# Two chained networks: latent attention, experts, convolution, state-space, dilated attention

A Trainium2 kernel in raw Bass, and a series of changes to it. Each change is traced through the code, then its result is given.

Each engine is a `Lane` whose operations and waits are recorded as items and later replayed onto the engine, and a `Mark` is a count on a semaphore that another lane can wait for. ACT, DVE and Pool wait by default for the last operation counted on their own `done` before the next one. SP streams weights into six `ring` slots, PE multiplies into eight PSUM banks, and the stages share one SBUF `arena`. In `moe`, block 0 handles two experts per trip with `cap` rows each, and an overflow loop under a flag handles the remaining blocks one expert at a time. Expert outputs go to `y_rows` in DRAM, from which Pool gathers each token's two rows for the weighted sum.

## The inputs

The reference program's inputs, by name, type and shape:

~~~text
x: float32 [1, 256, 1024]
c: float32 [1, 1024]
ctx: float32 [1, 256, 1024]
c_ctx: float32 [1024]
w_mod: float32 [2, 1024, 6144]
b_mod: float32 [2, 6144]
norm_mix_g: float32 [2, 1024]
norm_ffn_g: float32 [2, 1024]
mla_w_dq: float32 [1, 1024, 512]
mla_g_q: float32 [1, 512]
mla_w_uq: float32 [1, 512, 1536]
mla_w_dkv: float32 [1, 1024, 320]
mla_g_kv: float32 [1, 256]
mla_w_ukv: float32 [1, 256, 2048]
mla_w_o: float32 [1, 1024, 1024]
conv_w_in: float32 [1, 1024, 3072]
conv_w: float32 [1, 3, 1024]
conv_w_out: float32 [1, 1024, 1024]
gqa_w_qkv: float32 [0, 1024, 4096]
gqa_q_norm_g: float32 [0, 128]
gqa_k_norm_g: float32 [0, 128]
gqa_w_o: float32 [0, 2048, 1024]
moe_w_group: float32 [2, 1024, 4]
moe_b_group: float32 [2, 4]
moe_w_expert: float32 [2, 1024, 32]
moe_b_expert: float32 [2, 32]
moe_w_gate: float32 [2, 32, 1024, 512]
moe_w_up: float32 [2, 32, 1024, 512]
moe_w_down: float32 [2, 32, 512, 1024]
final_norm_g: float32 [1024]
a_norm_2: float32 [1, 1024]
ssm_w_in_2: float32 [1, 1024, 6176]
ssm_conv_w_2: float32 [1, 4, 4096]
ssm_conv_b_2: float32 [1, 4096]
ssm_dt_bias_2: float32 [1, 32]
ssm_a_log_2: float32 [1, 32]
ssm_d_2: float32 [1, 32]
ssm_norm_2: float32 [1, 2048]
ssm_w_out_2: float32 [1, 2048, 1024]
kv_norm_2: float32 [1024]
w_kv_2: float32 [1024, 1536]
b_norm_2: float32 [1, 1024]
att_w_q_2: float32 [1, 1024, 3072]
att_w_o_2: float32 [1, 1024, 1024]
ffn_norm_2: float32 [2, 1024]
ffn_w_up_2: float32 [2, 1024, 5632]
ffn_conv_w_2: float32 [2, 3, 5632]
ffn_w_down_2: float32 [2, 2816, 1024]
final_norm_2: float32 [1024]
~~~

## The kernel

This version passes the check below. Parts that the changes do not touch are left out, as marked.

~~~python
from contextlib import ExitStack
import numpy as np
import concourse.bass as bass
from concourse import mybir
from concourse.alu_op_type import AluOpType as ALU
F32 = mybir.dt.float32
I32 = mybir.dt.int32
U32 = mybir.dt.uint32
ACT = mybir.ActivationFunctionType
AX = mybir.AxisListType
P = 128
BANK = 512
SLOT = 4096
RING = 6
D = 1024
KD = D // P
SEQ = 256
CTX = 256
N_MOD = 6
GRID_W = 64
MLA_HEADS = 8
MLA_NOPE = 128
MLA_ROPE = 64
MLA_V = 128
MLA_Q_LORA = 512
MLA_KV_LORA = 256
ROPE_THETA = 10000.0
NORM_EPS = 1e-6
GROUPS = 4
PER_GROUP = 8
EXPERTS = GROUPS * PER_GROUP
FF = 512
KF = FF // P
CONV_W = 3
D_INNER = 2048
HEAD_P = 64
HEADS = D_INNER // HEAD_P
SSM_G = 8
STATE = 128
HG = HEADS // SSM_G
SSM_CONV = 4
CHUNK = 128
GATED_EPS = 1e-5
PATTERNS = ((128, 1), (512, 4), (2048, 16))
N_PAT = len(PATTERNS)
ATT_HEADS = 8
ATT_KV = 2
ATT_D = 128
ROPE_DIM = ATT_D // 4
ROPE_THETA_2 = 500000.0
FFN = 2816
KFF = FFN // P
FFN_CONV = 3
CAP = (96, 80)
NEG = -1e30
BIG = 3.0e38
def column_layout():
    parts = [("cond", (KD, 2)), ("b_mod", (2, N_MOD * KD)), ("norm_mix", (2, KD)), ("norm_ffn", (2, KD)),
             ("g_q", (MLA_Q_LORA // P,)), ("g_kv", (MLA_KV_LORA // P,)), ("conv_w", (KD, CONV_W)),
             ("final_1", (KD,)), ("a_norm", (KD,)), ("ssm_conv_w", (32, SSM_CONV)), ("ssm_conv_b", (32,)),
             ("ssm_norm", (16,)), ("kv_norm", (KD,)), ("b_norm", (KD,)), ("ffn_norm", (2, KD)),
             ("ffn_conv_w", (2, 2 * KFF, FFN_CONV)), ("final_2", (KD,)), ("token", (4,))]
    at, out = 0, {}
    for name, shape in parts:
        out[name] = (at, shape)
        at += int(np.prod(shape))
    return out, at
# ... lines 68 to 75 left out
MATS = ["ident", "ones_1024", "ones_512", "ones_256", "ones", "before", "upto"]
def att_keys(qt):
    return (qt + 1) * P
class Counter:
    def __init__(self, sem, step=1):
        self.sem, self.step, self.n, self.base, self.per, self.loop = sem, step, 0, 0, 0, None
    def raised(self, loop):
        self.enter(loop)
        self.n += self.step
        return Mark(self, self.n, self.loop)
    def enter(self, loop):
        if self.loop is not loop:
            assert loop is not None
            self.loop, self.base, self.n = loop, self.n, 0
            loop.counters.append(self)
    def now(self):
        return Mark(self, self.n, self.loop)
class Mark:
    def __init__(self, counter, off, loop, frame=None):
        self.counter, self.off, self.loop = counter, off, loop
    def value(self, index, shift):
        if self.loop is None:
            return self.off
# ... lines 99 to 104 left out
class Later:
    mark = None
    def set(self, mark):
        self.mark = mark
class Loop:
    def __init__(self, shape):
        self.shape, self.trips = shape, int(np.prod(shape))
        self.counters, self.frames = [], {}
class Lane:
    def __init__(self, program, name, sem):
        self.program, self.name, self.items, self.done = program, name, [], Counter(sem)
        self.in_order = name in ("act", "dve", "pool")
        self.waited = {}
    def wait(self, *marks):
        for m in marks:
            if m is None:
                continue
            if isinstance(m, Later):
                self.items.append(("wait", m, -1))
                continue
            key = (m.counter, m.loop)
            if m.off <= self.waited.get(key, 0):
                continue
            self.waited[key] = m.off
            self.items.append(("wait", m, 0))
    def do(self, fn, *marks, inc=None, mark=True, loose=False):
        self.wait(*marks)
        if self.in_order and not loose:
            self.wait(self.done.now())
        counter = (inc or self.done) if mark else None
        self.items.append(("op", fn, counter))
        return counter.raised(self.program.loop) if counter else None
    def chain(self, fn, *marks, inc=None):
        return self.do(fn, *marks, self.done.now(), inc=inc)
    def replay(self, engine, items=None, index=None, indices=None):
        for item in (self.items if items is None else items):
            kind = item[0]
            if kind == "wait":
                mark = item[1].mark if isinstance(item[1], Later) else item[1]
                here = index if mark.loop is not None and mark.loop is self.running else None
                value = mark.value(here, item[2])
                if isinstance(value, int) and value <= 0:
                    continue
                engine.wait_ge(mark.counter.sem, value)
            elif kind == "op":
                got = item[1](engine, indices)
                if item[2] is not None:
                    got.then_inc(item[2].sem, item[2].step)
            elif kind == "loop":
                _, loop, body = item
                outer, self.running = self.running, loop
                if len(loop.shape) == 1:
                    with engine.Fori(0, loop.shape[0], 1) as i:
                        self.replay(engine, body, i, (i,))
                else:
                    with engine.Fori(0, loop.shape[0], 1) as a:
                        with engine.Fori(0, loop.shape[1], 1) as b:
                            self.replay(engine, body, a * loop.shape[1] + b, (a, b))
                self.running = outer
            elif kind == "if":
                _, flag, body = item
                self.flag = value = engine.value_load(flag, min_val=0, max_val=4096)
                with engine.If(value > 0):
                    self.replay(engine, body)
            elif kind == "either":
                _, yes, no, counter = item
                with engine.If(self.flag > 0):
                    yes(engine).then_inc(counter.sem, counter.step)
                with engine.Else():
                    no(engine).then_inc(counter.sem, counter.step)
    def either(self, yes, no, *marks, inc):
        self.wait(*marks, self.done.now())
        self.items.append(("either", yes, no, inc))
        return inc.raised(self.program.loop)
    running = None
    flag = None
class Program:
    def __init__(self, nc, ctx):
        self.nc, self.ctx, self.loop = nc, ctx, None
        self.pe, self.act, self.dve, self.pool, self.sp = (
            Lane(self, n, self.semaphore("done_" + n)) for n in ("pe", "act", "dve", "pool", "sp"))
        self.lanes = [self.pe, self.act, self.dve, self.pool, self.sp]
        self.bank_at = 0
        self.bank_free = [[] for _ in range(8)]
    def semaphore(self, name):
        return self.ctx.enter_context(self.nc.semaphore(name))
    def counter(self, name, step=16):
        return Counter(self.semaphore(name), step)
# ... lines 193 to 203 left out
    def loop_begin(self, *shape):
        assert self.loop is None
        self.loop = Loop(shape)
        self.outer = [lane.items for lane in self.lanes]
        for lane in self.lanes:
            lane.items, lane.waited = [], {}
            if lane.in_order:
                lane.last = Later()
                lane.wait(lane.last)
        return self.loop
    def loop_end(self):
        loop, self.loop = self.loop, None
        for lane in self.lanes:
            if lane.in_order:
                lane.last.set(lane.done.now())
        for c in loop.counters:
            loop.frames[c] = (c.base, c.n)
            c.per, c.n, c.loop = c.n, c.base + c.n * loop.trips, None
        for lane, items in zip(self.lanes, self.outer):
            body, lane.items, lane.waited = lane.items, items, {}
            if body:
                items.append(("loop", loop, body))
    def branch_begin(self, name):
        self.saved = [(lane.items, lane.done, lane.waited) for lane in self.lanes]
        for lane in self.lanes:
            lane.items, lane.waited = [], {}
            lane.done = Counter(self.semaphore(name + "_" + lane.name))
    def branch_end(self, flag):
        for lane, (items, done, waited) in zip(self.lanes, self.saved):
            body, lane.items, lane.done, lane.waited = lane.items, items, done, waited
            items.append(("if", flag, body))
class Ring:
    def __init__(self, g):
        self.g = g
        nc = g.nc
        self.slots = [g.ctx.enter_context(nc.sbuf_tensor(f"ring_{i}", [P, SLOT], F32)) for i in range(RING)]
        self.landed = [g.counter(f"landed_{i}") for i in range(RING)]
        self.free = g.counter("ring_free", 1)
        self.total, self.loop, self.here = 0, None, 0
    def load(self, *pieces):
        g = self.g
        if g.loop is not self.loop:
# ... lines 246 to 253 left out
        if number >= RING:
            g.sp.items.append(("wait", Mark(self.free, off, g.loop), 0))
        views = []
        for shape, first, source, *part in pieces:
# ... lines 258 to 267 left out
class Arena:
    def __init__(self, tensor, size):
        self.tensor, self.size, self.at = tensor, size, 0
    def take(self, *shape):
# ... lines 272 to 278 left out
        return view
def along(ap, n):
    return ap.unsqueeze(len(ap.shape)).broadcast_to([*ap.shape, n])
def across(ap, n, dim=1):
    shape = list(ap.shape)
    return ap.unsqueeze(dim).broadcast_to([*shape[:dim], n, *shape[dim:]])
class Kernel:
    def __init__(self, nc, ctx, a, stop=None):
        self.nc, self.a, self.stop = nc, a, stop
        self.g = g = Program(nc, ctx)
        self.pe, self.act, self.dve, self.pool, self.sp = g.lanes
        self.ring = Ring(g)
        def sb(name, shape, dt=F32):
            return ctx.enter_context(nc.sbuf_tensor(name, shape, dt))
        self.sb = sb
        self.psum = [ctx.enter_context(nc.psum_tensor(f"bank_{i}", [P, BANK], F32)) for i in range(8)]
        self.layout, ncol = column_layout()
        self.row_at, nrow = row_layout()
        self.cols, self.rows = sb("cols", [P, ncol]), sb("rows", [P, nrow])
        self.mats = sb("mats", [P, len(MATS), P])
        self.X = sb("residual", [P, KD, SEQ + CTX])
        self.A = sb("normed", [P, KD, SEQ + CTX])
        self.rstd = sb("rstd", [P, SEQ + CTX])
        self.mod = sb("mod", [P, 2, N_MOD * KD, 2])
        self.gain = sb("gain", [P, 2, 2, KD, 2])
        self.arena_size = 17600
        self.arena_tensor = sb("arena", [P, self.arena_size])
        self.loads = g.counter("loads")
# ... lines 307 to 316 left out
    def mat(self, name):
        return self.mats[:, MATS.index(name), :]
    def stage(self):
        self.g.meet()
        return Arena(self.arena_tensor, self.arena_size)
    def fetch(self, out, source, *marks):
        return self.act.do(lambda e, i: e.dma_start(out, source), *marks, inc=self.loads)
    def mm(self, out, lhsT, rhs, start, stop, mark=False, inc=None, wait=(), shared=False):
        return self.pe.do(lambda e, i: e.matmul(out, lhsT, rhs, start=start, stop=stop, skip_group_check=shared),
                          *wait, inc=inc, mark=mark)
    def product(self, out, lhs, rhs, n_k, last=None, wait=()):
        self.pe.wait(*wait)
        for k in range(n_k):
            end = k == n_k - 1
            m = self.mm(out, lhs(k), rhs(k), k == 0, end, mark=end, inc=last if end else None)
        return m
    def turn(self, out, in_, rows=P, mark=False, wait=()):
        return self.pe.do(lambda e, i: e.transpose(out, in_, self.mats[0:rows, 0, 0:rows]), *wait, mark=mark)
    def tt(self, lane, out, a, b, op, *marks, chain=False):
        f = lane.chain if chain else lane.do
        return f(lambda e, i: e.tensor_tensor(out, a, b, op), *marks)
    def ts(self, lane, out, a, s1, s2, op0, op1, *marks, chain=False):
        f = lane.chain if chain else lane.do
        if s2 is None:
            return f(lambda e, i: e.tensor_scalar(out, a, s1, None, op0), *marks)
        return f(lambda e, i: e.tensor_scalar(out, a, s1, s2, op0, op1), *marks)
    def stt(self, out, a, s, b, op0, op1, *marks, chain=False):
        f = self.dve.chain if chain else self.dve.do
        return f(lambda e, i: e.scalar_tensor_tensor(out, a, s, b, op0, op1), *marks)
    def fn(self, out, a, func, *marks, bias=0.0, scale=1.0, total=None, chain=False):
        f = self.act.chain if chain else self.act.do
        return f(lambda e, i: e.activation(out, a, func, bias=bias, scale=scale, accum_out=total), *marks)
    def copy(self, lane, out, a, *marks, chain=False):
        f = lane.chain if chain else lane.do
        if lane is self.act:
            return f(lambda e, i: e.activation(out, a, ACT.Copy), *marks)
        return f(lambda e, i: e.tensor_copy(out, a), *marks)
# ... lines 354 to 382 left out
    def simple_norm(self, gain, dst=None, T=SEQ):
        dst = self.A if dst is None else dst
        stat = self.mean_square(self.X, KD, T, D, NORM_EPS, dst)
        return self.scaled(dst, self.X, gain, T, KD, stat)
    def weights(self, source, n_k, first, n):
        w = source.rearrange("(k p) n -> p k n", p=P)[:, :, first:first + n]
        (view,), mark = self.ring.load(((n_k, n), 0, lambda i: w))
        return view, mark
    def linear(self, source, n_k, n_out, rhs, T, evac, *marks, width=512):
        for first in range(0, n_out, width):
            w, landed = self.weights(source, n_k, first, min(width, n_out - first))
            tiles = min(width, n_out - first) // P
            for t in range(tiles):
                b = self.g.bank()
                out = self.psum[b][:, 0:T]
                m = self.product(out, lambda k: w[:, k, t * P:(t + 1) * P], rhs, n_k,
                                 last=self.ring.free if t == tiles - 1 else None, wait=(landed, *marks))
                self.g.bank_free[b] = [evac(first // P + t, out, m)]
    def add_gated(self, layer, j):
        def evac(m, out, mark):
            for c in range(out.shape[1] // SEQ):
                cols = slice(c * SEQ, (c + 1) * SEQ)
                last = self.stt(self.X[:, m, cols], out[:, cols], self.mod[:, layer, j * KD + m, c:c + 1],
                                self.X[:, m, cols], ALU.mult, ALU.add, mark)
            return last
        return evac
    def add_plain(self, m, out, mark):
        return self.tt(self.dve, self.X[:, m, 0:SEQ], out, self.X[:, m, 0:SEQ], ALU.add, mark)
    def start(self):
        a = self.a
        self.g.loaded = self.fetch(self.cols[:, :], a["cols"])
        self.fetch(self.rows[:, :], a["rows"].partition_broadcast(P) if len(a["rows"].shape) == 1
                   else a["rows"].broadcast_to([P, a["rows"].shape[1]]))
        self.fetch(self.mats[:, :, :], a["mats"])
        self.fetch(self.X[:, :, 0:SEQ], a["xT"].rearrange("(k p) t -> p k t", p=P))
        m = self.fetch(self.X[:, :, SEQ:SEQ + CTX], a["ctxT"].rearrange("(k p) t -> p k t", p=P))
        for lane in (self.pe, self.act, self.dve, self.pool):
            lane.wait(m)
        cond = self.col("cond")
        self.silu_cond = self.sb("silu_cond", [P, KD, 2])
        self.cond_mark = self.fn(self.silu_cond[:, :, :], cond, ACT.Silu)
    def modulation(self, layer):
        b = self.g.bank()
        n_tiles = N_MOD * KD
        out = self.psum[b][:, 0:2 * n_tiles].rearrange("p (m c) -> p m c", c=2)
        for first in range(0, N_MOD * D, 512):
            w, landed = self.weights(self.a["w_mod"][layer], KD, first, 512)
            for t in range(4):
                m = self.product(out[:, first // P + t, :], lambda k: w[:, k, t * P:(t + 1) * P],
                                 lambda k: self.silu_cond[:, k, :], KD, last=self.ring.free if t == 3 else None,
                                 wait=(landed, self.cond_mark))
        mod = self.mod[:, layer, :, :]
        m = self.tt(self.dve, mod, out, along(self.col("b_mod")[:, layer, :], 2), ALU.add, m)
        self.g.bank_free[b] = [m]
        for which, (j, norm) in enumerate(((1, "norm_mix"), (4, "norm_ffn"))):
            self.stt(self.gain[:, layer, which, :, :], mod[:, j * KD:(j + 1) * KD, :], 1.0,
                     along(self.col(norm)[:, layer, :], 2), ALU.add, ALU.mult, m)
        self.act.wait(m)
    def mla(self):
        g, a, T = self.g, self.a, SEQ + CTX
        ar = self.stage()
        CQ = ar.take(4, T)
        ar.at = 0
        score_buf = [ar.take(BANK) for _ in range(4)]
        CKV, KPE, QN, QR = ar.take(2, T), ar.take(2, T), ar.take(MLA_HEADS, T), ar.take(MLA_HEADS // 2, T)
        V, KN, PT = ar.take(4, MLA_HEADS * P), ar.take(2, T), ar.take(4, SEQ)
        PTC = ar.take(2, CTX)
# ... lines 450 to 499 left out
        wq = a["mla_w_uq"][0].rearrange("(k p) (h c) -> p k h c", p=P, c=hw)
        q_marks = []
        for c in range(2):
            pieces = []
            heads = slice(4 * c, 4 * c + 4)
            for k in range(4):
                pieces.append(((4, 768), 0, lambda i, k=k, heads=heads: wq[:, k, heads, 0:MLA_NOPE],
                               lambda v, k=k: v[:, k, 0:512].rearrange("p (h c) -> p h c", h=4)))
                pieces.append(((4, 768), 0, lambda i, k=k, heads=heads: wq[:, k, heads, MLA_NOPE:hw],
                               lambda v, k=k: v[:, k, 512:768].rearrange("p (h c) -> p h c", h=4)))
            (w, *_), landed = self.ring.load(*pieces)
            for t in range(6):
                b = g.bank()
                out = self.psum[b][:, :]
                end = self.product(out, lambda k: w[:, k, t * P:(t + 1) * P], lambda k: CQ[:, k, :], 4,
                                   last=self.ring.free if t == 5 else None, wait=(landed, done))
                dst = QN[:, 4 * c + t, :] if t < 4 else QR[:, 2 * c + t - 4, :]
                m = self.fn(dst, out, ACT.Copy, end, scale=scale)
# ... lines 518 to 520 left out
                q_marks.append(m)
        self.pe.wait(self.act.done.now(), self.dve.done.now())
        wkv = a["mla_w_ukv"][0].rearrange("(k p) n -> p k n", p=P)
        (w,), landed = self.ring.load(((2, 2 * MLA_HEADS * P), 0, lambda i: wkv))
# ... lines 525 to 532 left out
        OT = self.A
# ... lines 534 to 536 left out
        def scores(h):
            b = g.bank()
            kn = KN[:, h % 2, :]
            end = self.product(self.psum[b][:, :], lambda k: w_heads[:, k, h, 0, :], lambda k: CKV[:, k, :], 2,
                               last=self.ring.free if h == MLA_HEADS - 1 else None)
            m = self.copy(self.dve, kn, self.psum[b][:, :], end, kn_free[h % 2])
            g.bank_free[b] = [m]
            self.pe.wait(m)
            probs = []
            for q in range(T // P):
                lat = q < SEQ // P
                keys = slice(0, T) if lat else slice(SEQ, T)
                n = T if lat else CTX
                if q != 3:
                    b = g.bank()
                at = 0 if q != 3 else CTX
                out = self.psum[b][:, at:at + n]
                self.mm(out, QN[:, h, q * P:(q + 1) * P], kn[:, keys], True, False)
                end = self.mm(out, QR[:, h // 2, q * P:(q + 1) * P], KPE[:, h % 2, keys], False, True, mark=True)
                probs.append((q, b, out, n, end))
            kn_free[h % 2] = end
            return probs
        def softmax(probs):
            marks = []
            for q, b, out, n, e1 in probs:
                e1 = e1 if q < 2 else probs[3][4]
                buf = score_buf[q][:, 0:n]
                top, total, inv = small[:, 0, q:q + 1], small[:, 1, q:q + 1], small[:, 2, q:q + 1]
                m = self.dve.do(lambda e, i, o=top, s=out: e.tensor_reduce(o, s, AX.X, ALU.max, negate=True),
                                e1, self.act.done.now())
                m = self.fn(buf, out, ACT.Exp, m, score_free[q], bias=top, total=total)
                g.bank_free[b] = [m]
                m = self.dve.do(lambda e, i, o=inv, s=total: e.reciprocal(o, s), m)
                marks.append(self.ts(self.dve, buf, buf, inv, None, ALU.mult, None, chain=True))
            return marks
        def values(h, marks):
            for q in range(2):
                b = g.bank()
                for k in range(4):
                    end = self.turn(self.psum[b][:, k * P:(k + 1) * P], score_buf[q][:, k * P:(k + 1) * P],
                                    mark=k == 3, wait=(marks[q],))
                score_free[q] = end
                m = self.copy(self.act, PT[:, :, q * P:(q + 1) * P],
                              self.psum[b][:, :].rearrange("p (k q) -> p k q", k=4), end, pt_free[0])
                g.bank_free[b] = [m]
            b = g.bank()
            for q in range(2):
                for k in range(2):
                    end = self.turn(self.psum[b][:, (2 * q + k) * P:(2 * q + k + 1) * P],
                                    score_buf[2 + q][:, k * P:(k + 1) * P], mark=k == 1, wait=(marks[2 + q],))
                score_free[2 + q] = end
            mc = self.copy(self.act, PTC.rearrange("p k (q c) -> p q k c", q=2),
                           self.psum[b][:, :].rearrange("p (q k c) -> p q k c", q=2, k=2), end, pt_free[1])
            g.bank_free[b] = [mc]
            b = g.bank()
            for k in range(4):
                self.mm(self.psum[b][:, 0:SEQ], V[:, k, h * P:(h + 1) * P], PT[:, k, :], k == 0, k == 3,
                        wait=(m, v_mark))
            for k in range(2):
                end = self.mm(self.psum[b][:, SEQ:T], V[:, 2 + k, h * P:(h + 1) * P], PTC[:, k, :], k == 0, k == 1,
                              mark=k == 1, wait=(mc,))
            pt_free[0] = pt_free[1] = end
            m = self.copy(self.dve, OT[:, h, :], self.psum[b][:, :], end)
            g.bank_free[b] = [m]
            return m
        marks = softmax(scores(0))
        for h in range(MLA_HEADS):
            after = scores(h + 1) if h + 1 < MLA_HEADS else None
            out_mark = values(h, marks)
            marks = softmax(after) if after else None
        self.linear(a["mla_w_o"][0], KD, D, lambda k: OT[:, k, :], T, self.add_gated(0, 2), out_mark)
    def conv_mixer(self):
        g, a, T = self.g, self.a, SEQ
        ar = self.stage()
        B, C, V, Z = ar.take(KD, T), ar.take(KD, T), ar.take(2, T + 2), ar.take(KD, T)
        pads = self.pool.do(lambda e, i: e.memset(V, 0.0))
# ... lines 613 to 640 left out
    def moe(self, layer, T, cap):
        g, a, ring = self.g, self.a, self.ring
        NT = T // P
        n_blocks = -(-T // cap)
        f_rows = self.nc.dram_tensor(f"f_rows_{layer}", [T, D], F32, kind="Internal").ap()
        y_rows = self.nc.dram_tensor(f"y_rows_{layer}", [n_blocks * EXPERTS * cap, D], F32, kind="Internal").ap()
# ... lines 647 to 658 left out
        W = ar.take(KD, GROUPS + EXPERTS)
# ... lines 660 to 686 left out
        dve, act = self.dve, self.act
        def softmax(x, n, top, total):
            dve.chain(lambda e, i: e.tensor_reduce(top, x, AX.X, ALU.max))
            m = self.tt(dve, x, x, along(top, n), ALU.subtract, chain=True)
            m = self.fn(x, x, ACT.Exp, m)
            dve.chain(lambda e, i: e.tensor_reduce(total, x, AX.X, ALU.add), m)
            dve.chain(lambda e, i: e.reciprocal(total, total))
            self.tt(dve, x, x, along(total, n), ALU.mult, chain=True)
        def reduced(out, x):
            return dve.chain(lambda e, i: e.tensor_reduce(out, x, AX.X, ALU.add))
# ... lines 697 to 735 left out
        for t in range(NT):
            out = self.psum[b][:, t * EXPERTS:(t + 1) * EXPERTS]
            for s in range(t):
                self.mm(out, self.mat("ones"), both[:, s, :], s == 0, False, wait=(m_both,))
            self.mm(out, self.mat("before"), both[:, t, :], t == 0, True, wait=(m_both,))
        out = self.psum[b][:, NT * EXPERTS:(NT + 1) * EXPERTS]
        for t in range(NT):
# ... lines 743 to 772 left out
        def index_block(n):
# ... lines 774 to 779 left out
            for j in range(2):
                for t in range(NT):
                    last = j == 1 and t == NT - 1
                    end = self.mm(out, slot[:, j, t * cap:(t + 1) * cap], named[:, j, t * EXPERTS:(t + 1) * EXPERTS],
                                  j == 0 and t == 0, last, mark=last, wait=(m,))
            m = self.copy(dve, index_i[0:cap, n * EXPERTS:(n + 1) * EXPERTS], out, end)
            g.bank_free[b] = [m]
# ... lines 787 to 795 left out
        index_buf = index_u.bitcast(I32)
        offset = bass.IndirectOffsetOnAxis
        per_bank = min(KD, BANK // cap)
        n_turned = -(-KD // per_bank)
        def gather(j, column, counter, *marks):
            m = self.pool.do(lambda e, i: e.tensor_copy(index_buf[0:cap, j:j + 1], index_i[0:cap, column(i)]), *marks)
            self.pool.items.append(("op", lambda e, i: e.drain(), None))
            return self.pool.do(lambda e, i: e.indirect_dma_start(
                out=xe[0:cap, j, :], out_offset=None, in_=f_rows,
                in_offset=offset(ap=index_buf[0:cap, j:j + 1].bitcast(U32), axis=0)), inc=counter, loose=True)
        def turned(j, gathered, banks, *marks):
            self.pe.wait(*marks)
            for n, b in enumerate(banks):
                lo, hi = n * per_bank, min(KD, (n + 1) * per_bank)
                for k in range(lo, hi):
                    end = self.turn(self.psum[b][:, (k - lo) * cap:(k - lo + 1) * cap],
                                    xe[0:cap, j, k * P:(k + 1) * P], rows=cap, mark=k == hi - 1, wait=(gathered,))
                m = self.copy(dve, xt[:, j, lo * cap:hi * cap], self.psum[b][:, 0:(hi - lo) * cap], end)
            return m, end
        def expert(j, x_ready, w, landed, frees, between, h_before, y_before, stored):
            bg, bu, b0, b1 = 4, 5, 6, 7
            self.pe.wait(x_ready, h_before)
            ends = []
            for which, b in ((0, bg), (1, bu)):
                for n in range(KF):
                    ends.append(self.product(self.psum[b][:, n * cap:(n + 1) * cap],
                                lambda k: w[which][:, k, n * P:(n + 1) * P],
                                lambda k: xt[:, j, k * cap:(k + 1) * cap], KD,
                                last=frees if n == KF - 1 else None, wait=(landed[which],)))
            hs = ht[:, j, :]
            m = self.fn(act_h, self.psum[bg][:, 0:KF * cap], ACT.Silu, ends[KF - 1], h_before)
            h_ready = self.tt(dve, hs, act_h, self.psum[bu][:, 0:KF * cap], ALU.mult, m, ends[-1])
            between()
            self.pe.wait(landed[2], h_ready, *y_before)
            out = []
            for n, (b, lane) in enumerate(((b0, dve), (b1, act))):
                end = self.product(self.psum[b][0:cap, :], lambda k: hs[:, k * cap:(k + 1) * cap],
                                   lambda k: w[2][:, k, n * 512:(n + 1) * 512], KF, last=frees if n else None)
                out.append(self.copy(lane, yb[0:cap, j, n * 512:(n + 1) * 512], self.psum[b][0:cap, :], end, stored))
            return h_ready, tuple(out)
        def store(j, row, counter, *marks):
            return act.do(lambda e, i: e.dma_start(y_rows[row(i), :], yb[0:cap, j, :]), *marks, inc=counter)
        tb = [[0, 1][:n_turned], [2, 3][:n_turned]]
# ... lines 839 to 849 left out
        for j in range(2):
# ... lines 851 to 856 left out
            def between(j=j):
                if j == 0:
                    x_ready[1], _ = turned(1, carried["gathered1"], tb[1])
                else:
                    m, end = turned(0, gathered0, tb[0])
                    carried["x_ready0"].set(m)
                    carried["turned0"].set(end)
            h, y = expert(j, x_ready[j], pieces, landed, ring.free, between, **wait_for[j])
            stored = store(j, lambda i, j=j: bass.ds(i[0] * (2 * cap) + j * cap, cap), s_yout[j], *y)
            carried[f"store{j}"].set(stored)
# ... lines 867 to 882 left out
        banks_before, g.bank_free = g.bank_free, [[] for _ in range(8)]
        self.sp.wait(all_free, *before)
        for n in range(1, n_blocks):
            index_block(n)
        marks = [lane.done.now() for lane in g.lanes[:4]]
        for lane in g.lanes:
            lane.wait(*marks)
        m_landed, m_gather, m_out = (g.counter(f"{name}_{n}") for n in ("landed", "gathered", "y_out"))
        g.loop_begin(n_blocks - 1, EXPERTS)
        stored_before = Later()
        self.sp.wait(stored_before)
        linear_index = lambda i: i[0] * EXPERTS + i[1]
        views = []
        for slot_no, (view, shape) in enumerate(((gate, (KD, FF)), (up, (KD, FF)), (down, (KF, D)))):
            v = ring.slots[slot_no][:, :].rearrange("p (k n) -> p k n", k=shape[0])
            landed = self.sp.do(lambda e, i, v=v, view=view: e.dma_start(
                v, view[bass.ds(i[1], 1)].rearrange("x p k n -> p (x k) n")), inc=m_landed)
            views.append(v)
        gathered = gather(0, lambda i: bass.ds(linear_index(i) + EXPERTS, 1), m_gather)
        x_mark, _ = turned(0, gathered, tb[0])
        h, y = expert(0, x_mark, views, [landed] * 3, None, lambda: None, None, (), None)
        out = store(0, lambda i: bass.ds(linear_index(i) * cap + EXPERTS * cap, cap), m_out, *y)
        stored_before.set(out)
        marks = [lane.done.now() for lane in g.lanes[:4]]
        for lane in g.lanes[:4]:
            lane.wait(*marks, out, gathered)
        g.loop_end()
        self.sp.wait(m_out.now())
        g.bank_free = banks_before
        g.branch_end(flag[0:1, 0:1].bitcast(I32))
        ar.at = keep
        ga = [[ar.take(D) for _ in range(2)] for _ in range(2)]
        self.pool.wait(*y_out)
        free = [None, None]
        for t in range(NT):
            pair = ga[t % 2]
            for j in range(2):
                def fetch_rows(e, source, j=j, t=t, o=pair[j]):
                    return e.indirect_dma_start(out=o, out_offset=None, in_=source, in_offset=offset(
                        ap=dest[j][:, t:t + 1].bitcast(U32), axis=0))
                back = self.pool.either(lambda e, f=fetch_rows: f(e, y_rows),
                                        lambda e, f=fetch_rows: f(e, y_rows[0:EXPERTS * cap, :]),
                                        free[t % 2], inc=s_back[t % 2])
            self.ts(dve, pair[0], pair[0], weight[0][:, t:t + 1], None, ALU.mult, None, back)
            m = self.stt(pair[0], pair[1], weight[1][:, t:t + 1], pair[0], ALU.mult, ALU.add, chain=True)
            for half in range(2):
                b = g.bank()
                for k in range(4):
                    end = self.turn(self.psum[b][:, k * P:(k + 1) * P],
                                    pair[0][:, (4 * half + k) * P:(4 * half + k + 1) * P], mark=k == 3, wait=(m,))
                for k in range(4):
                    kk = 4 * half + k
# ... lines 935 to 940 left out
    def ssm(self):
        g, a, T, ring = self.g, self.a, SEQ, self.ring
        dve, act, pool, pe = self.dve, self.act, self.pool, self.pe
        NC = T // CHUNK
        ar = self.stage()
        Z, XBC = ar.take(NC, D_INNER), ar.take(32, T)
# ... lines 947 to 955 left out
        A = self.A
        for n in range(D_INNER // 512):
            w, landed = self.weights(w_in, KD, n * 512, 512)
            for c in range(NC):
                b = g.bank()
                end = self.product(self.psum[b][:, :], lambda k: A[:, k, c * P:(c + 1) * P], lambda k: w[:, k, :], KD,
                                   last=ring.free if c == NC - 1 else None, wait=(landed, ready))
                m = self.fn(Z[:, c, n * 512:(n + 1) * 512], self.psum[b][:, :], ACT.Silu, end)
                g.bank_free[b] = [m]
# ... lines 965 to 980 left out
        for c in range(NC):
            end = self.product(self.psum[b][:, c * HEADS:(c + 1) * HEADS], lambda k: A[:, k, c * P:(c + 1) * P],
                               lambda k: w[:, k, :], KD, last=ring.free if c == NC - 1 else None, wait=(landed,))
        raw = self.psum[b][:, 0:NC * HEADS].rearrange("p (c h) -> p c h", c=NC)
        m = self.tt(dve, dt, raw, across(self.row("dt_bias"), NC), ALU.add, end)
# ... lines 986 to 1013 left out
        XS = A[:, :, :].rearrange("p k t -> p (k t)").rearrange("p (c n) -> p c n", c=NC)
        BT = PB.rearrange("p a b -> p (a b)")[:, 0:SSM_G * STATE]
        XC = [ar.take(SSM_G, HG * HEAD_P), self.X[:, :, SEQ:]]
# ... lines 1017 to 1039 left out
        R = [cut(0, 512), cut(1, 512)]
        E = [cut(2, 512), cut(3, 512)]
        CB = [cut(16, 128), cut(17, 128)]
        XD, PREV, YO = cut(9, 256), cut(10, 256), cut(11, 256)
# ... lines 1044 to 1116 left out
        YT = Z.rearrange("p c n -> p (c n)").rearrange("p (m t) -> p m t", m=16)
# ... lines 1118 to 1129 left out
    def ffn(self, layer):
# ... lines 1131 to 1140 left out
        for n in range(KFF // 2):
# ... lines 1142 to 1144 left out
            for t in range(2):
# ... lines 1146 to 1148 left out
                for j, w in enumerate((wg, wv)):
                    end = self.product(self.psum[b][:, j * T:(j + 1) * T], lambda k: w[:, k, t * P:(t + 1) * P],
                                       lambda k: self.A[:, k, 0:T], KD,
                                       last=ring.free if t == 1 and j == 1 else None, wait=(landed, ready))
                mark = self.copy(act, PB[:, s, :, pad:], self.psum[b][:, :].rearrange("p (j t) -> p j t", j=2),
                                 end, pb_free[s])
# ... lines 1155 to 1179 left out
    def dilated(self):
# ... lines 1181 to 1184 left out
        Q, K, V = ar.take(N_PAT * ATT_HEADS, T), ar.take(n_kv, T), ar.take(2, n_kv * ATT_D)
# ... lines 1186 to 1188 left out
        S = [ar.take(w) for w in widths]
        turned = ar.take(2, T)
        small = ar.take(3, 2)
        A = self.A.rearrange("p k t -> p (k t)")
        AK, AQ = (A[:, j * KD * T:(j + 1) * KD * T].rearrange("p (k t) -> p k t", k=KD) for j in range(2))
# ... lines 1194 to 1201 left out
        R = ROPE_DIM
        def rotary(two, mark):
# ... lines 1204 to 1210 left out
            return self.tt(dve, two[0:R], two[0:R], turned[0:R], ALU.add, chain=True)
        def heads(w, landed, n, rhs, dst, scale, last):
            for t in range(0, n, 2):
                b = g.bank()
# ... lines 1215 to 1220 left out
                g.bank_free[b] = [m]
                waiting.append((two, m))
                if len(waiting) > 1:
                    rotary(*waiting.pop(0))
        def tokens(w, landed, cols, dst_at, last):
            n = cols.stop - cols.start
            for c in range(2):
                b = g.bank()
                end = self.product(self.psum[b][:, 0:n], lambda k: AK[:, k, c * P:(c + 1) * P], lambda k: w[:, k, cols],
                                   KD, last=ring.free if last and c == 1 else None, wait=(landed, ready))
                m = self.copy(act, V[:, c, dst_at:dst_at + n], self.psum[b][:, 0:n], end)
                g.bank_free[b] = [m]
# ... lines 1233 to 1247 left out
        OT = AQ
        PT = [AK.rearrange("p k t -> p (k t)")[:, 0:widths[0]], AK.rearrange("p k t -> p (k t)")[:, widths[0]:sum(widths)]]
        s_free, pt_free = [None, None], [None, None]
        def scores(h, q):
            kv, n = h // (ATT_HEADS // ATT_KV), att_keys(q)
            banks, at = [], 0
            for p in range(N_PAT):
                if (at + n) > BANK or p == 0:
                    b, at = g.bank(), 0
                    banks.append([b, p, 0])
                end = self.mm(self.psum[b][:, at:at + n], Q[:, p * ATT_HEADS + h, q * P:(q + 1) * P],
                              K[:, p * ATT_KV + kv, 0:n], True, True, mark=True)
                at += n
                banks[-1][2] = at
            base = 0 if q == 0 else widths[0]
            for b, p, w in banks:
                lo = p * n
                m = self.tt(dve, S[q][:, lo:lo + w], self.psum[b][:, 0:w], mask[:, base + lo:base + lo + w], ALU.add,
                            end, s_free[q])
                g.bank_free[b] = [m]
            top, total, inv = (small[:, j, q:q + 1] for j in range(3))
            m = dve.chain(lambda e, i: e.tensor_reduce(top, S[q], AX.X, ALU.max, negate=True))
            m = self.fn(S[q], S[q], ACT.Exp, m, bias=top, total=total)
            dve.do(lambda e, i: e.reciprocal(inv, total), m)
            return self.ts(dve, S[q], S[q], inv, None, ALU.mult, None, chain=True)
        def values(h, q, mark):
            kv, n_b = h // (ATT_HEADS // ATT_KV), q + 1
            blocks = N_PAT * n_b
            for lo in range(0, blocks, 4):
                b = g.bank()
                hi = min(blocks, lo + 4)
                for j in range(lo, hi):
                    end = self.turn(self.psum[b][:, (j - lo) * P:(j - lo + 1) * P], S[q][:, j * P:(j + 1) * P],
                                    mark=j == hi - 1, wait=(mark,))
                m = self.copy(act, PT[q][:, lo * P:hi * P], self.psum[b][:, 0:(hi - lo) * P], end, pt_free[q])
                g.bank_free[b] = [m]
            s_free[q] = end
            b = g.bank()
            for j in range(blocks):
                p, c = divmod(j, n_b)
                at = (p * ATT_KV + kv) * ATT_D
                end = self.mm(self.psum[b][:, 0:P], V[:, c, at:at + ATT_D], PT[q][:, j * P:(j + 1) * P],
                              j == 0, j == blocks - 1, mark=j == blocks - 1, wait=(m,))
            pt_free[q] = end
            m = self.copy(dve, OT[:, h, q * P:(q + 1) * P], self.psum[b][:, 0:P], end)
            g.bank_free[b] = [m]
            return m
# ... lines 1295 to 1301 left out
    def finish(self):
# ... lines 1303 to 1307 left out
        for lane in self.g.lanes:
            lane.wait(m)
    def between_networks(self):
        self.stage()
        stat = self.mean_square(self.X, KD, SEQ, D, NORM_EPS, self.A)
# ... lines 1313 to 1317 left out
                 "gpsimd": block.gpsimd, "sync": block.sync}[name](lambda e, lane=lane: lane.replay(e))
def build(nc, a, stop=None):
    with ExitStack() as ctx:
        k = Kernel(nc, ctx, a)
        k.start()
        k.modulation(0)
        stages = [k.mla, lambda: k.moe(0, SEQ + CTX, CAP[0]), lambda: k.modulation(1), k.conv_mixer,
                  lambda: k.moe(1, SEQ, CAP[1]), k.between_networks, k.ssm, lambda: k.ffn(0), k.dilated,
                  lambda: k.ffn(1), k.finish]
        for f in stages[:stop]:
            f()
        if stop is not None:
            k.stage()
            out = k.g.counter("dump")
# ... lines 1332 to 1335 left out
_WEIGHTS = ["w_mod", "mla_w_dq", "mla_w_uq", "mla_w_dkv", "mla_w_ukv", "mla_w_o", "conv_w_in", "conv_w_out",
# ... lines 1337 to 1396 left out
def kernel(**inputs):
# ... lines 1398 to 1401 left out
    for name, x in arrays_of(inputs).items():
        arrays[f"in_{name}"] = x
        a[name] = nc.dram_tensor(f"in_{name}", x.shape, mybir.dt.from_np(x.dtype), kind="ExternalInput").ap()
    a["y"] = nc.dram_tensor("y", [D, SEQ], F32, kind="ExternalOutput").ap()
# ... lines 1406 to 1409 left out
~~~

## The check

Each version is built for the chip and then run in the instruction-level simulator with its race detector on. The run must end, and the outputs must be finite and agree with the reference within bounds. A version can fail by a data race (a PSUM bank conflict among them), a semaphore race, a deadlock, NaN or inf, wrong values, a read of memory that it has not written, or a refusal by the build. The simulator fills memory that was never written with NaN and refuses most reads of bytes that still belong to an earlier tile.

## Change 1, to the kernel above

~~~diff
--- before.py
+++ after.py
@@ -51,7 +51,6 @@
 FFN = 2816
 KFF = FFN // P
 FFN_CONV = 3
-CAP = (96, 80)
 NEG = -1e30
 BIG = 3.0e38
 def column_layout():
@@ -127,12 +126,12 @@
                 continue
             self.waited[key] = m.off
             self.items.append(("wait", m, 0))
-    def do(self, fn, *marks, inc=None, mark=True, loose=False):
+    def do(self, fn, *marks, inc=None, mark=True, loose=False, alone=False):
         self.wait(*marks)
         if self.in_order and not loose:
             self.wait(self.done.now())
         counter = (inc or self.done) if mark else None
-        self.items.append(("op", fn, counter))
+        self.items.append(("op", fn, counter, alone))
         return counter.raised(self.program.loop) if counter else None
     def chain(self, fn, *marks, inc=None):
         return self.do(fn, *marks, self.done.now(), inc=inc)
@@ -146,6 +145,7 @@
                 if isinstance(value, int) and value <= 0:
                     continue
                 engine.wait_ge(mark.counter.sem, value)
+                by_register = not isinstance(value, int)
             elif kind == "op":
                 got = item[1](engine, indices)
                 if item[2] is not None:
@@ -799,10 +799,10 @@
         n_turned = -(-KD // per_bank)
         def gather(j, column, counter, *marks):
             m = self.pool.do(lambda e, i: e.tensor_copy(index_buf[0:cap, j:j + 1], index_i[0:cap, column(i)]), *marks)
-            self.pool.items.append(("op", lambda e, i: e.drain(), None))
+            self.pool.wait(m)
             return self.pool.do(lambda e, i: e.indirect_dma_start(
                 out=xe[0:cap, j, :], out_offset=None, in_=f_rows,
-                in_offset=offset(ap=index_buf[0:cap, j:j + 1].bitcast(U32), axis=0)), inc=counter, loose=True)
+                in_offset=offset(ap=index_buf[0:cap, j:j + 1].bitcast(U32), axis=0)), inc=counter, alone=True)
         def turned(j, gathered, banks, *marks):
             self.pe.wait(*marks)
             for n, b in enumerate(banks):
@@ -889,8 +889,6 @@
             lane.wait(*marks)
         m_landed, m_gather, m_out = (g.counter(f"{name}_{n}") for n in ("landed", "gathered", "y_out"))
         g.loop_begin(n_blocks - 1, EXPERTS)
-        stored_before = Later()
-        self.sp.wait(stored_before)
         linear_index = lambda i: i[0] * EXPERTS + i[1]
         views = []
         for slot_no, (view, shape) in enumerate(((gate, (KD, FF)), (up, (KD, FF)), (down, (KF, D)))):
@@ -902,12 +900,10 @@
         x_mark, _ = turned(0, gathered, tb[0])
         h, y = expert(0, x_mark, views, [landed] * 3, None, lambda: None, None, (), None)
         out = store(0, lambda i: bass.ds(linear_index(i) * cap + EXPERTS * cap, cap), m_out, *y)
-        stored_before.set(out)
         marks = [lane.done.now() for lane in g.lanes[:4]]
-        for lane in g.lanes[:4]:
+        for lane in g.lanes:
             lane.wait(*marks, out, gathered)
         g.loop_end()
-        self.sp.wait(m_out.now())
         g.bank_free = banks_before
         g.branch_end(flag[0:1, 0:1].bitcast(I32))
         ar.at = keep
@@ -1321,8 +1317,8 @@
         k = Kernel(nc, ctx, a)
         k.start()
         k.modulation(0)
-        stages = [k.mla, lambda: k.moe(0, SEQ + CTX, CAP[0]), lambda: k.modulation(1), k.conv_mixer,
-                  lambda: k.moe(1, SEQ, CAP[1]), k.between_networks, k.ssm, lambda: k.ffn(0), k.dilated,
+        stages = [k.mla, lambda: k.moe(0, SEQ + CTX, 96), lambda: k.modulation(1), k.conv_mixer,
+                  lambda: k.moe(1, SEQ, 64), k.between_networks, k.ssm, lambda: k.ffn(0), k.dilated,
                   lambda: k.ffn(1), k.finish]
         for f in stages[:stop]:
             f()
~~~

This change replaces the drain in `gather` with a wait on the index copy, lets every lane including SP wait at the end of the overflow loop in place of `stored_before`, and sets the second capacity to 64. Two things are to be checked: whether `index_buf` is complete before each indirect DMA reads it, and whether SP reloads the `ring` slots only after the previous trip's readers finish.

In `gather`, Pool's `tensor_copy` writes `index_buf[0:cap, j:j + 1]` and raises Pool's `done`; its mark is `m`. `self.pool.wait(m)` puts a wait for that count ahead of the indirect DMA, whose offsets are that column. The automatic wait in `do` names the same count, and `m.off <= self.waited.get(key, 0)` drops the duplicate. The Trainium skill (GPSIMD Engine Reference) says that Pool order alone does not order its cores and that a wait on the producer's completion semaphore does. The column is complete when it is read.

In an overflow trip SP issues three DMAs into `ring.slots[slot_no]`, and their readers are the `product` calls of `expert`. `frees` is `None`, so each product's end raises PE's `done`, and the trip's last count belongs to the second down product. Matmuls complete in program order (TensorE: Matmul & The Clock Gate), so that count covers every gate, up and down read. SP waits for it before the next trip.

At 64, four blocks cover 256 rows, and 8 × 64 columns fill one 512-column bank.

Verdict: it passes the check.

Result: the version passed the check.

## Change 2, on top of change 1

~~~diff
--- before.py
+++ after.py
@@ -126,12 +126,12 @@
                 continue
             self.waited[key] = m.off
             self.items.append(("wait", m, 0))
-    def do(self, fn, *marks, inc=None, mark=True, loose=False, alone=False):
+    def do(self, fn, *marks, inc=None, mark=True, loose=False):
         self.wait(*marks)
         if self.in_order and not loose:
             self.wait(self.done.now())
         counter = (inc or self.done) if mark else None
-        self.items.append(("op", fn, counter, alone))
+        self.items.append(("op", fn, counter))
         return counter.raised(self.program.loop) if counter else None
     def chain(self, fn, *marks, inc=None):
         return self.do(fn, *marks, self.done.now(), inc=inc)
@@ -145,7 +145,6 @@
                 if isinstance(value, int) and value <= 0:
                     continue
                 engine.wait_ge(mark.counter.sem, value)
-                by_register = not isinstance(value, int)
             elif kind == "op":
                 got = item[1](engine, indices)
                 if item[2] is not None:
@@ -163,21 +162,10 @@
                 self.running = outer
             elif kind == "if":
                 _, flag, body = item
-                self.flag = value = engine.value_load(flag, min_val=0, max_val=4096)
+                value = engine.value_load(flag, min_val=0, max_val=4096)
                 with engine.If(value > 0):
                     self.replay(engine, body)
-            elif kind == "either":
-                _, yes, no, counter = item
-                with engine.If(self.flag > 0):
-                    yes(engine).then_inc(counter.sem, counter.step)
-                with engine.Else():
-                    no(engine).then_inc(counter.sem, counter.step)
-    def either(self, yes, no, *marks, inc):
-        self.wait(*marks, self.done.now())
-        self.items.append(("either", yes, no, inc))
-        return inc.raised(self.program.loop)
     running = None
-    flag = None
 class Program:
     def __init__(self, nc, ctx):
         self.nc, self.ctx, self.loop = nc, ctx, None
@@ -410,7 +398,7 @@
         return self.tt(self.dve, self.X[:, m, 0:SEQ], out, self.X[:, m, 0:SEQ], ALU.add, mark)
     def start(self):
         a = self.a
-        self.g.loaded = self.fetch(self.cols[:, :], a["cols"])
+        m = self.fetch(self.cols[:, :], a["cols"])
         self.fetch(self.rows[:, :], a["rows"].partition_broadcast(P) if len(a["rows"].shape) == 1
                    else a["rows"].broadcast_to([P, a["rows"].shape[1]]))
         self.fetch(self.mats[:, :, :], a["mats"])
@@ -503,9 +491,9 @@
             pieces = []
             heads = slice(4 * c, 4 * c + 4)
             for k in range(4):
-                pieces.append(((4, 768), 0, lambda i, k=k, heads=heads: wq[:, k, heads, 0:MLA_NOPE],
+                pieces.append(((4, 768), 0, lambda i, k=k: wq[:, k, heads, 0:MLA_NOPE],
                                lambda v, k=k: v[:, k, 0:512].rearrange("p (h c) -> p h c", h=4)))
-                pieces.append(((4, 768), 0, lambda i, k=k, heads=heads: wq[:, k, heads, MLA_NOPE:hw],
+                pieces.append(((4, 768), 0, lambda i, k=k: wq[:, k, heads, MLA_NOPE:hw],
                                lambda v, k=k: v[:, k, 512:768].rearrange("p (h c) -> p h c", h=4)))
             (w, *_), landed = self.ring.load(*pieces)
             for t in range(6):
@@ -555,8 +543,6 @@
                 end = self.mm(out, QR[:, h // 2, q * P:(q + 1) * P], KPE[:, h % 2, keys], False, True, mark=True)
                 probs.append((q, b, out, n, end))
             kn_free[h % 2] = end
-            return probs
-        def softmax(probs):
             marks = []
             for q, b, out, n, e1 in probs:
                 e1 = e1 if q < 2 else probs[3][4]
@@ -599,11 +585,11 @@
             m = self.copy(self.dve, OT[:, h, :], self.psum[b][:, :], end)
             g.bank_free[b] = [m]
             return m
-        marks = softmax(scores(0))
+        before = scores(0)
         for h in range(MLA_HEADS):
             after = scores(h + 1) if h + 1 < MLA_HEADS else None
-            out_mark = values(h, marks)
-            marks = softmax(after) if after else None
+            out_mark = values(h, before)
+            before = after
         self.linear(a["mla_w_o"][0], KD, D, lambda k: OT[:, k, :], T, self.add_gated(0, 2), out_mark)
     def conv_mixer(self):
         g, a, T = self.g, self.a, SEQ
@@ -802,7 +788,7 @@
             self.pool.wait(m)
             return self.pool.do(lambda e, i: e.indirect_dma_start(
                 out=xe[0:cap, j, :], out_offset=None, in_=f_rows,
-                in_offset=offset(ap=index_buf[0:cap, j:j + 1].bitcast(U32), axis=0)), inc=counter, alone=True)
+                in_offset=offset(ap=index_buf[0:cap, j:j + 1].bitcast(U32), axis=0)), inc=counter)
         def turned(j, gathered, banks, *marks):
             self.pe.wait(*marks)
             for n, b in enumerate(banks):
@@ -913,12 +899,9 @@
         for t in range(NT):
             pair = ga[t % 2]
             for j in range(2):
-                def fetch_rows(e, source, j=j, t=t, o=pair[j]):
-                    return e.indirect_dma_start(out=o, out_offset=None, in_=source, in_offset=offset(
-                        ap=dest[j][:, t:t + 1].bitcast(U32), axis=0))
-                back = self.pool.either(lambda e, f=fetch_rows: f(e, y_rows),
-                                        lambda e, f=fetch_rows: f(e, y_rows[0:EXPERTS * cap, :]),
-                                        free[t % 2], inc=s_back[t % 2])
+                back = self.pool.do(lambda e, i, j=j, t=t, o=pair[j]: e.indirect_dma_start(
+                    out=o, out_offset=None, in_=y_rows,
+                    in_offset=offset(ap=dest[j][:, t:t + 1].bitcast(U32), axis=0)), free[t % 2], inc=s_back[t % 2])
             self.ts(dve, pair[0], pair[0], weight[0][:, t:t + 1], None, ALU.mult, None, back)
             m = self.stt(pair[0], pair[1], weight[1][:, t:t + 1], pair[0], ALU.mult, ALU.add, chain=True)
             for half in range(2):
~~~

This change makes the combining gather read `y_rows` unconditionally, folds `softmax` into `scores` in `mla`, and drops the `heads` default argument from the query-weight lambdas. Two things are to be checked: whether each query-weight lambda uses its own pass's `heads` when it is called, and whether `score_buf` keeps head h's probabilities until `values(h)` has transposed them.

The lambdas read the name `heads`, which the loop rebinds from `slice(0, 4)` to `slice(4, 8)`. A call within a pass gets that pass's slice; a call after the loop gets `slice(4, 8)` for both. Either slice takes four heads into the same ring columns, so this place bears on values alone, and those are compared only after the run has ended.

`scores(h + 1)` is recorded before `values(h, before)`. It now contains the `ACT.Exp` that writes `buf`, a view of `score_buf[q]`. There are four such buffers, one per q and none per head. The line that ties `score_free[q]` to head h's transposes, `score_free[q] = end`, stands in `values(h)`, which is not yet recorded.

Take head 1, q = 0. Through `m`, the `tensor_reduce` that waits for `e1`, the Exp is ordered after the end of head 1's own q = 0 scores and after nothing later on PE. On PE six score matmuls for q = 1, 2, 3 follow, and only then does `values(0)` turn `score_buf[0]`. Nothing orders the arena write after those reads, so head 0's probabilities can be overwritten before they are read.

Verdict: it fails with a data race.

Result: the version failed with a data race.

~~~text
RaceCondition: Single-core race (core 0)
WRITE(arena) without proper synchronization with prior op READ(arena) which is PE instruction #544, but this WRITE is only synchronized with PE instructions through #537.
Prior Instruction I-655 :  PE Matmult out=[dt.float32@bank_4_set:[[512, 128], [1, 128]]] in=[dt.float32@mats_set:[[896, 128], [1, 128]], dt.float32@arena_set:[[17600, 128], [1, 128]]] start_tensor_calc=True stop_tensor_calc=True is_transpose=True tile_size=(128, 128) tile_position=(0, 0) 
Current Instruction I-5546 : ACT Activation wait:S[done_act]>=59 out=[dt.float32@arena_set:[[17600, 128], [1, 512]], dt.float32@arena_set+17544:[[17600, 128], [1, 1]]] in=[dt.float32@bank_1_set:[[512, 128], [1, 512]], dt.float32@arena_set+17536:[[17600, 128], [1, 1]], 1, 0] func=ActivationFunctionType.Exp  update:S[done_act]++1
~~~

## Change 3, to the kernel above

~~~diff
--- before.py
+++ after.py
@@ -889,8 +889,6 @@
             lane.wait(*marks)
         m_landed, m_gather, m_out = (g.counter(f"{name}_{n}") for n in ("landed", "gathered", "y_out"))
         g.loop_begin(n_blocks - 1, EXPERTS)
-        stored_before = Later()
-        self.sp.wait(stored_before)
         linear_index = lambda i: i[0] * EXPERTS + i[1]
         views = []
         for slot_no, (view, shape) in enumerate(((gate, (KD, FF)), (up, (KD, FF)), (down, (KF, D)))):
@@ -902,12 +900,10 @@
         x_mark, _ = turned(0, gathered, tb[0])
         h, y = expert(0, x_mark, views, [landed] * 3, None, lambda: None, None, (), None)
         out = store(0, lambda i: bass.ds(linear_index(i) * cap + EXPERTS * cap, cap), m_out, *y)
-        stored_before.set(out)
         marks = [lane.done.now() for lane in g.lanes[:4]]
-        for lane in g.lanes[:4]:
+        for lane in g.lanes:
             lane.wait(*marks, out, gathered)
         g.loop_end()
-        self.sp.wait(m_out.now())
         g.bank_free = banks_before
         g.branch_end(flag[0:1, 0:1].bitcast(I32))
         ar.at = keep
~~~

This change removes the `stored_before` wait at the head of the overflow loop and SP's `m_out` wait after it, and adds SP to the lanes that wait at the end of each trip. Two things are to be checked: whether SP overwrites the `ring` slots only after the previous trip's matmuls have read them, and whether the last trip's stores to `y_rows` land before the combining gather.

In each overflow trip SP issues three DMAs into `ring.slots[slot_no]`, then meets the new wait. Their readers are the gate, up and down products of `expert`. With `frees` as `None`, four gate ends, four up ends and two down ends raise PE's `done`, the second down end last. The Trainium skill (TensorE: Matmul & The Clock Gate) says matmuls complete in program order, so PE's `now()` covers every read. SP starts the next trip's DMAs only past that count. It waits after issuing its own loads, so no lane is kept from what it needs.

`store` issues one DMA per trip with `inc=m_out`, a step of 16, and `out` is its mark. Pool is the fourth lane, inside `g.lanes[:4]` before and inside `g.lanes` now, so it waits for `out` in every trip, the last included. A full 16 means the data has landed (DMA: Bandwidth & Descriptors). The combining gather is a Pool item recorded after `branch_end`, behind that wait. SP's removed `m_out.now()` wait named a count that SP's own last trip already reaches.

Verdict: it passes the check.

Result: the version passed the check.

## Change 4, to the kernel above

~~~diff
--- before.py
+++ after.py
@@ -917,12 +917,9 @@
         for t in range(NT):
             pair = ga[t % 2]
             for j in range(2):
-                def fetch_rows(e, source, j=j, t=t, o=pair[j]):
-                    return e.indirect_dma_start(out=o, out_offset=None, in_=source, in_offset=offset(
-                        ap=dest[j][:, t:t + 1].bitcast(U32), axis=0))
-                back = self.pool.either(lambda e, f=fetch_rows: f(e, y_rows),
-                                        lambda e, f=fetch_rows: f(e, y_rows[0:EXPERTS * cap, :]),
-                                        free[t % 2], inc=s_back[t % 2])
+                back = self.pool.do(lambda e, i, j=j, t=t, o=pair[j]: e.indirect_dma_start(
+                    out=o, out_offset=None, in_=y_rows,
+                    in_offset=offset(ap=dest[j][:, t:t + 1].bitcast(U32), axis=0)), free[t % 2], inc=s_back[t % 2])
             self.ts(dve, pair[0], pair[0], weight[0][:, t:t + 1], None, ALU.mult, None, back)
             m = self.stt(pair[0], pair[1], weight[1][:, t:t + 1], pair[0], ALU.mult, ALU.add, chain=True)
             for half in range(2):
@@ -1321,8 +1318,8 @@
         k = Kernel(nc, ctx, a)
         k.start()
         k.modulation(0)
-        stages = [k.mla, lambda: k.moe(0, SEQ + CTX, CAP[0]), lambda: k.modulation(1), k.conv_mixer,
-                  lambda: k.moe(1, SEQ, CAP[1]), k.between_networks, k.ssm, lambda: k.ffn(0), k.dilated,
+        stages = [k.mla, lambda: k.moe(0, SEQ + CTX, 96), lambda: k.modulation(1), k.conv_mixer,
+                  lambda: k.moe(1, SEQ, 64), k.between_networks, k.ssm, lambda: k.ffn(0), k.dilated,
                   lambda: k.ffn(1), k.finish]
         for f in stages[:stop]:
             f()
~~~

This change replaces the flag-dependent `either` around the combining gather with one indirect DMA from all of `y_rows`, and lowers the second `moe` capacity from 80 to 64. Two things are to be checked: whether everything the gather reads from `y_rows` has been written whether or not the overflow branch runs, and whether `n_blocks`, `per_bank` and `n_turned` cover all rows at the new capacity.

Both arms of the `either` took their offsets from `dest[j][:, t:t + 1]`, and the arm for a zero flag applied them to `y_rows[0:EXPERTS * cap, :]`. For that arm to be right, the offsets with a zero flag can name rows of block 0 only, so the wider source adds no row to the read. `self.pool.wait(*y_out)` still stands ahead of it. With a positive flag the second layer's overflow loop makes 3 × 32 = 96 trips of 64 rows, from row 2048 up to 8192, which is the height of `y_rows`. Pool waits for `out` in every one of those trips. `do` also keeps the two waits that `either` made, on `free[t % 2]` and on Pool's own `done`, and raises the same `s_back[t % 2]`.

At capacity 64 `n_blocks` is 256 / 64 = 4, so all 256 rows have a place. `per_bank` is min(8, 512 // 64) = 8 and `n_turned` is 1: one bank takes all eight turned tiles in exactly 512 columns. The gate and up products use 4 × 64 = 256 columns of their banks. Every row and tile is covered.

Verdict: it passes the check.

Result: the version passed the check.
